# A change to a kernel

A Trainium2 kernel in Tile for eight cores. Each change is traced through the code before it is run; then its result is given, and at the end why.

## The inputs

From the reference program:

~~~python
D_MODEL = 1024
BATCH = 1
SEQ = 512
DEPTH = 1
N_HEADS = 16
N_KV_HEADS = 2
GROUP = N_HEADS // N_KV_HEADS
HEAD_DIM = 64
WINDOW = 128
BLOCK = 128
ATTN_SCALE = 1.0 / math.sqrt(HEAD_DIM)
NEG_INF = -1e30
POOL_WINDOWS = (2, 4, 8, 16)
N_POOL_GROUPS = len(POOL_WINDOWS)
POOL_GROUP = 128
POOL_W = N_POOL_GROUPS * POOL_GROUP
Q_W = N_HEADS * HEAD_DIM
KV_W = N_KV_HEADS * HEAD_DIM
IN_W = Q_W + 2 * KV_W + POOL_W + 2 * D_MODEL
SPLITS = (Q_W, Q_W + KV_W, Q_W + 2 * KV_W, Q_W + 2 * KV_W + POOL_W, Q_W + 2 * KV_W + POOL_W + D_MODEL)
PEER_HEADS = 8
N_KEYS = 128
N_EXPERTS = N_KEYS * N_KEYS
D_KEY = 256
D_HALF = D_KEY // 2
PEER_TOPK = 16
PEER_CHUNK = 128
EPS = 1e-5
kernel_name = 'hybrid_swa_pool_peer_block'
_drawn_inputs = setup_float32
def setup_float32(seed: int = 0) -> dict:
    key = jax.random.key(0)
    ks = jax.random.split(key, 16)
    f32 = jnp.float32
    L = DEPTH
    nrm = lambda k, shape, std: jax.random.normal(k, shape, f32) * std
    return {
        'x': jax.random.normal(ks[0], (BATCH, SEQ, D_MODEL), f32),
        'ln_mix_g': 1.0 + nrm(ks[1], (L, D_MODEL), 0.05),
        'w_in': nrm(ks[2], (L, D_MODEL, IN_W), D_MODEL ** -0.5),
        'b_in': nrm(ks[3], (L, IN_W), 0.02),
        'attn_sinks': nrm(ks[4], (L, N_HEADS), 0.5),
        'w_attn_up': nrm(ks[5], (L, Q_W, D_MODEL), Q_W ** -0.5),
        'w_pool_grp': nrm(ks[6], (L, N_POOL_GROUPS, POOL_GROUP, POOL_GROUP), POOL_GROUP ** -0.5),
        'pool_scale': 1.0 + nrm(ks[7], (L, POOL_W), 0.1),
        'w_pool_up': nrm(ks[8], (L, POOL_W, D_MODEL), POOL_W ** -0.5),
        'w_o': nrm(ks[9], (L, D_MODEL, D_MODEL), D_MODEL ** -0.5),
        'ln_ffn_g': 1.0 + nrm(ks[10], (L, D_MODEL), 0.05),
        'w_query': nrm(ks[11], (L, D_MODEL, PEER_HEADS * D_KEY), D_MODEL ** -0.5),
        'sub_keys': nrm(ks[12], (L, PEER_HEADS, 2, N_KEYS, D_HALF), D_HALF ** -0.5),
        'u_experts': nrm(ks[13], (L, N_EXPERTS, D_MODEL), D_MODEL ** -0.5),
        'v_experts': nrm(ks[14], (L, N_EXPERTS, D_MODEL), PEER_HEADS ** -0.5),
        'ln_final_g': 1.0 + nrm(ks[15], (D_MODEL,), 0.05),
    }
def setup_float32(seed=0):
    import zlib
    import numpy as np
    out = dict(_drawn_inputs(seed))
    spreads = {}
    factors = {'b_in': 2.749, 'attn_sinks': 8.0}
    for name, (base, spread) in spreads.items():
        noise = np.random.default_rng([zlib.crc32(name.encode()), seed]).standard_normal(out[name].shape)
        drawn = base * np.exp(spread * noise) if base else spread * noise
        out[name] = __import__('jax').numpy.asarray(drawn.astype(out[name].dtype))
    for name, factor in factors.items():
        out[name] = (out[name] * factor).astype(out[name].dtype)
    return out
def setup_inputs():
    return {k: jnp.asarray(v).astype(jnp.bfloat16) for k, v in setup_float32(0).items()}
~~~

## The kernel

This version passes the check below. Parts that the changes do not touch are left out, as marked.

~~~python
import math
import concourse.bass as bass
from concourse import mybir
BF = mybir.dt.bfloat16
F32 = mybir.dt.float32
I32 = mybir.dt.int32
OP = mybir.AluOpType
AF = mybir.ActivationFunctionType
AX = mybir.AxisListType
G8 = [list(range(8))]
MESH = ("core_a", "core_b", "hbm")
NEG = -1.0e30
def input_shard_spec():
    return {
        "w_query": (None, None, MESH),
        "sub_keys": (None, MESH, None, None, None),
        "u_experts": (None, MESH, None),
        "v_experts": (None, MESH, None),
    }
def kernel(tc, ins, outs):
    nc = tc.nc
    out = outs[0]
    V, A, P, T, S = nc.vector, nc.scalar, nc.gpsimd, nc.tensor, nc.sync
# ... lines 24 to 34 left out
    SYNC = mybir.DependencyInfo(mybir.DependencyClass.Sync, mybir.DependencyReason.DATA)
    def a2a(dst, src, pattern, stream, **kw):
        with tc.collective(replica_groups=G8, shared_outs=[dst], sems=1, stream=stream) as cc:
            (recv,) = cc.sems
            inc = cc.remote_dma_broadcast_einops(dst, src, remote_sem=recv, **{kw.pop("kind", "rearrange"): pattern}, **kw)
            cc.wait_inc(recv, inc, acquire=[dst])
    pid_s = S.partition_id()
    pid_v = V.partition_id()
    with tc.sbuf_pool(name="c", bufs=1) as C:
        hT = C.tile([128, 8, 64], F32, name="hT")
        hN = C.tile([64, 4, 2, 128], F32, name="hN")
        hR = C.tile([128, 2, 64, 4], F32, name="hR")
        gfin = C.tile([64, 256], F32, name="gfin")
        uT = C.tile([128, 16, 8, 128], BF, name="uT")
        skT = C.tile([128, 2, 128], BF, name="skT")
        xall = C.tile([128, 8, 8, 64], BF, name="xall")
        F_cm = tc.sbuf_pool(name="f", bufs=1)
        F = F_cm.__enter__()
        xt = F.tile([128, 4, 1024], BF, name="xt")
        for t in range(4):
            S.dma_start(out=xt[:, t, :], in_=x[t * 128:(t + 1) * 128, :])
        NR = 52
        rA = F.tile([NR, 128], BF, name="rA")
        A.dma_start(out=rA[0:8, :], in_=ins["ln_mix_g"][0].rearrange("(k p) -> k p", p=128))
        wz = F.tile([128, 8, 640], BF, name="wz")
# ... lines 60 to 69 left out
        brow = F.tile([1, 144], BF, name="brow")
        gf4 = F.tile([4, 256], BF, name="gf4")
# ... lines 72 to 79 left out
        S.dma_start(out=brow[0:1, 0:128], in_=b_in[0:1, bass.ds(grp * 128 + 1280, 128)])
        wg = F.tile([128, 128], BF, name="wg")
        S.dma_start(out=wg[:], in_=w_grp[bass.ds(grp, 1), :, :].rearrange("o p n -> (o p) n"))
        wpu = F.tile([128, 4, 1024], BF, name="wpu")
        S.dma_start(out=wpu[:], in_=w_pup.rearrange("(k p) n -> p k n", p=128))
        wau = F.tile([128, 8, 1024], BF, name="wau")
# ... lines 86 to 88 left out
        S.dma_start(out=gf4[:], in_=ins["ln_final_g"].rearrange("(q f) -> q f", f=256))
        xo = F.tile([64, 1024], BF, name="xo")
        S.dma_start(out=xo[:], in_=x[bass.ds(pid_s * 64, 64), :])
        wo = F.tile([128, 8, 1024], BF, name="wo")
        wo3 = w_o.rearrange("(k p) n -> p k n", p=128)
        held1, held2 = [], []
# ... lines 95 to 98 left out
        wq = C.tile([128, 8, 256], BF, name="wq")
        held1.append(S.dma_start(out=wq[:], in_=w_q.rearrange("(k p) n -> p k n", p=128)))
        sk = F.tile([128, 2, 128], BF, name="sk")
        held1.append(S.dma_start(out=sk[:], in_=sub_keys[0].rearrange("s k d -> k s d")))
        u3 = u_e.rearrange("(i p) d -> p i d", p=128)
        uns = []
        for b in range(8):
            un = F.tile([128, 2, 1024], BF, name="un", bufs=6)
            ld = S.dma_start(out=un[:], in_=u3[:, 2 * b:2 * b + 2, :])
            (held1 if b < 2 else held2).append(ld)
            uns.append(un)
        EN = mybir.EngineType
        with tc.psum_pool(name="pf", bufs=1) as PF, tc.manual_schedule(engines={EN.PE, EN.DVE, EN.Activation}):
            def zt(dtype=F32):
                return PF.tile([128, 512], F32, name="z", tag="z", bufs=4)
            def tt_(shape):
                return PF.tile(shape, BF, name="t", tag="t", bufs=2)
            def smt(shape, dt=F32):
                return PF.tile(shape, dt, name="sm", tag="sm", bufs=1)
            ones_bf = C.tile([128, 128], BF, name="ones_bf")
            P.memset(ones_bf[:], 1.0)
            wide = F.tile([128, 512], BF, name="wide")
            P.memset(wide[:], 0.0)
            id_bf = C.tile([128, 128], BF, name="id_bf")
            P.affine_select(id_bf[:], ones_bf[:], [[-1, 128]], OP.is_equal, 0.0, base=0, channel_multiplier=1)
            nhalf = C.tile([128, 1], F32, name="nhalf")
            P.memset(nhalf[:], -0.5)
            def warm(n):
                wps = smt([128, 512])
                for _ in range(n):
                    T.matmul(wps[:], ones_bf[:], wide[:], start=True, stop=True)
            xnT = F.tile([128, 8, 512], BF, name="xnT")
            gmix = F.tile([128, 8], BF, name="gmix")
            xns, rss = {}, {}
            warm(8)
            def sq(t):
                junk = F.tile([128, 1024], BF, name="junk", bufs=2)
                ss = F.tile([128, 1], F32, name="ss", bufs=4)
                A.activation(junk[:], xt[:, t, :], AF.Square, accum_out=ss[:])
                ms = F.tile([128, 1], F32, name="ms", bufs=4)
                P.tensor_scalar(ms[:], ss[:], 1.0 / 1024, 1e-5, OP.mult, OP.add)
                rss[t] = F.tile([128, 1], F32, name="rs", bufs=4)
                P.tensor_tensor(rss[t][:], ms[:], nhalf[:], OP.pow)
            def xn_(t):
                xns[t] = F.tile([128, 1024], BF, name="xn", bufs=3)
                V.tensor_scalar(xns[t][:], xt[:, t, :], rss[t][:], None, OP.mult)
            def xT_(t):
                tp = tt_([128, 8, 128])
                for k in range(8):
                    T.transpose(tp[:, k, :], xns[t][:, k * 128:(k + 1) * 128], id_bf[:])
                xns[t] = tp
            def ev(t):
                V.tensor_tensor(xnT[:, :, t * 128:(t + 1) * 128], xns[t][:], gmix[:].unsqueeze(2).to_broadcast([128, 8, 128]), OP.mult)
            gp_ = smt([128, 8], BF)
            T.transpose(gp_[:], rA[0:8, :], id_bf[0:8, 0:8])
            V.tensor_copy(gmix[:], gp_[:])
            with tc.high_priority():
                for t in range(4):
                    sq(t)
            xn_(0)
            xT_(0)
            xn_(1)
# ... lines 161 to 163 left out
            xn_(2)
            ev(1)
            warm(2)
            xT_(2)
            xn_(3)
            ev(2)
            warm(2)
            xT_(3)
            ev(3)
            warm(2)
            gcols = F.tile([128, NR], BF, name="gcols")
            cB = F.tile([128, 5], F32, name="cB")
            sink = F.tile([128, 2], F32, name="sink")
            sink16 = F.tile([128, 16], F32, name="sink16")
            gffn = gcols[:, 8:16]
            pscf = cB[:, 4:5]
            gq_ = smt([128, NR], BF)
            T.transpose(gq_[:], rA[:], id_bf[0:NR, 0:NR])
            V.tensor_copy(gcols[:], gq_[:])
            sps = smt([128, 16])
            T.matmul(sps[:], ones_bf[0:1, :], brow[0:1, 128:144], start=True, stop=True)
            V.tensor_copy(sink16[:], sps[:])
            V.tensor_copy(cB[:, 0:1], gcols[:, bass.ds(pid_v + 16, 1)])
            V.tensor_copy(cB[:, 1:2], gcols[:, bass.ds(pid_v // 4 + 50, 1)])
            V.tensor_copy(cB[:, 2:4], gcols[:, bass.ds(pid_v * 2 + 30, 2)])
            V.tensor_copy(cB[:, 4:5], gcols[:, bass.ds(pid_v // 2 + 46, 1)])
            V.tensor_copy(sink[:], sink16[:, bass.ds(pid_v * 2, 2)])
            bh = F.tile([128, 4], F32, name="bh")
            V.tensor_scalar(bh[:], cB[:, 0:4], 0.5, None, OP.mult)
            kT = F.tile([128, 640], BF, name="kT")
            P.memset(kT[:, 0:128], 0.0)
            vk = F.tile([128, 5, 64], BF, name="vk")
            P.memset(vk[:, 0, :], 0.0)
            mask = F.tile([128, 256], BF, name="mask")
# ... lines 198 to 200 left out
            mask0 = F.tile([128, 256], BF, name="mask0")
            P.tensor_copy(mask0[:, 128:256], mask[:, 128:256])
            P.memset(mask0[:, 0:128], NEG)
            pm = F.tile([128, 4, 2, 128], BF, name="pm")
            w4 = F.tile([128, 4], F32, name="w4")
# ... lines 206 to 210 left out
            tio = F.tile([128, 128], F32, name="tio")
            P.iota(tio[:], [[1, 128]], base=1, channel_multiplier=0, allow_small_or_imprecise_dtypes=True)
            ones_f = C.tile([128, 128], F32, name="ones_f")
            P.memset(ones_f[:], 1.0)
            id_f = C.tile([128, 128], F32, name="id_f")
            P.affine_select(id_f[:], ones_f[:], [[-1, 128]], OP.is_equal, 0.0, base=0, channel_multiplier=1)
            io7 = C.tile([128, 256], I32, name="io7")
            P.iota(io7[:], [[0, 2], [1, 128]], base=0, channel_multiplier=0)
            iob = C.tile([128, 128, 16], BF, name="iob")
            P.iota(iob[:], [[1, 128], [0, 16]], base=0, channel_multiplier=0, allow_small_or_imprecise_dtypes=True)
            bones = C.tile([64, 16, 4], F32, name="bones")
# ... lines 222 to 224 left out
            rep = C.tile([4, 16, 4], BF, name="rep")
            P.affine_select(rep[:], ones_bf[0:4, 0:64].rearrange("p (a b) -> p a b", b=4), [[0, 16], [-1, 4]], OP.is_equal, 0.0, base=0, channel_multiplier=1)
            def zmm(o):
                ps = zt()
                for k in range(8):
                    T.matmul(ps[:], wz[:, k, o:o + 128], xnT[:, k, :], start=(k == 0), stop=(k == 7))
                return ps
            zkv = zmm(128)
            A.activation(kT[0:64, 128:640], zkv[0:64, :], AF.Identity, bias=cB[0:64, 1:2])
            V.tensor_scalar(kT[64:128, 128:640], zkv[0:64, :], cB[0:64, 1:2], None, OP.add)
            vT = F.tile([128, 512], BF, name="vT")
            V.tensor_scalar(vT[64:128, :], zkv[64:128, :], cB[64:128, 1:2], None, OP.add)
            zq = zmm(0)
            qT = F.tile([128, 512], BF, name="qT")
            A.activation(qT[:], zq[:], AF.Identity, bias=cB[:, 0:1])
            vps = tt_([128, 4, 64])
            for b in range(4):
                T.transpose(vps[:, b, :], vT[64:128, b * 128:(b + 1) * 128], id_bf[64:128, 64:128])
            V.tensor_copy(vk[:, 1:5, :], vps[:])
            ops = PF.tile([128, 512], F32, name="ops", tag="o", bufs=1)
            so = F.tile([128, 8, 64], BF, name="so")
            U = {}
            def a_sc(u):
                bp, h = divmod(u, 2)
                hsl = slice(64 * h, 64 * h + 64)
                sp = zt()
                spv = sp[:].rearrange("p (b k) -> p b k", b=2)
                for c in range(2):
                    b = 2 * bp + c
                    T.matmul(spv[:, c, :], id_bf[:], (mask if b else mask0)[:], start=True, stop=False)
                    T.matmul(spv[:, c, :], qT[hsl, b * 128:(b + 1) * 128], kT[hsl, b * 128:b * 128 + 256], start=False, stop=True)
                mx = F.tile([128, 2], F32, name="mx", bufs=2)
                V.tensor_reduce(mx[:], spv, AX.X, OP.max)
                mm = F.tile([128, 2], F32, name="mm", bufs=2)
                V.tensor_scalar(mm[:], mx[:], 0.125, sink[:, h:h + 1], OP.mult, OP.max)
                nm = F.tile([128, 2], F32, name="nm", bufs=2)
                V.tensor_scalar(nm[:], mm[:], -1.0, None, OP.mult)
                U[u] = (spv, nm)
            def a_exp(u):
                h = u % 2
                spv, nm = U[u]
                es = F.tile([128, 2], F32, name="es", bufs=2)
                pr = F.tile([128, 2, 256], BF, name="pr", bufs=2)
                sm = F.tile([128, 2], F32, name="sm", bufs=2)
                for c in range(2):
                    A.activation(pr[:, c, :], spv[:, c, :], AF.Exp, bias=nm[:, c:c + 1], scale=0.125, accum_out=sm[:, c:c + 1])
                A.activation(es[:], nm[:], AF.Exp, bias=sink[:, h:h + 1])
                U[u] = (es, pr, sm)
            def a_nrm(u):
                es, pr, sm = U[u]
                V.tensor_tensor(sm[:], sm[:], es[:], OP.add)
                rc = F.tile([128, 2], F32, name="rc", bufs=2)
                V.reciprocal(rc[:], sm[:])
                for c in range(2):
                    V.tensor_scalar(pr[:, c, :], pr[:, c, :], rc[:, c:c + 1], None, OP.mult)
            def a_T(u):
                es, pr, sm = U[u]
                pt = tt_([128, 2, 2, 128])
                for c in range(2):
                    for kb in range(2):
                        T.transpose(pt[:, c, kb, :], pr[:, c, kb * 128:(kb + 1) * 128], id_bf[:])
                pT = F.tile([128, 2, 2, 128], BF, name="pT", bufs=2)
                V.tensor_copy(pT[:], pt[:])
                U[u] = pT
            def a_pv(u):
                bp, h = divmod(u, 2)
                hsl = slice(64 * h, 64 * h + 64)
                pT = U[u]
                for c in range(2):
                    b = 2 * bp + c
                    for kb in range(2):
                        T.matmul(ops[hsl, b * 128:(b + 1) * 128], vk[:, b + kb, :], pT[:, c, kb, :], start=(kb == 0), stop=(kb == 1))
            s1 = F.tile([128, 8, 3, 64], BF, name="s1")
            pms = F.tile([128, 3, 128], BF, name="pms")
            invs = F.tile([128, 512], F32, name="invs")
            def pool_consts():
                gv = pid_v // 2
                wcol = F.tile([128, 1], F32, name="wcol")
                V.tensor_copy(wcol[:], w4[:, bass.ds(gv, 1)])
                V.tensor_copy(pms[:, 0:2, :], pm[:, bass.ds(gv, 1), :, :].rearrange("p o a b -> p (o a) b"))
                cnt = F.tile([128, 128], F32, name="cnt")
                V.tensor_scalar(cnt[:], tio[:], wcol[:], None, OP.min)
                dg = F.tile([128, 128], BF, name="dg")
                V.tensor_tensor(dg[:], cnt[:], id_bf[:], OP.mult)
                dg2 = F.tile([128, 128], BF, name="dg2")
                V.tensor_scalar(dg2[:], id_bf[:], wcol[:], None, OP.mult)
                V.reciprocal(invs[:, 0:16], cnt[:, 0:16])
                V.tensor_tensor(pms[:, 2, :], pms[:, 1, :], dg[:], OP.subtract)
                V.tensor_copy(invs[:, 16:512], invs[:, 15:16].to_broadcast([128, 496]))
                V.tensor_tensor(pms[:, 1, :], pms[:, 1, :], dg2[:], OP.subtract)
            pzs = F.tile([128, 4, 128], BF, name="pzs")
            def p_z():
                pz = zt()
                for t in range(4):
                    for k in range(8):
                        T.matmul(pz[:, t * 128:(t + 1) * 128], xnT[:, k, t * 128:(t + 1) * 128], wz[:, k, 256:384], start=(k == 0), stop=False)
                    T.matmul(pz[:, t * 128:(t + 1) * 128], ones_bf[0:1, :], brow[0:1, 0:128], start=False, stop=True)
                A.copy(pzs[:].rearrange("p a b -> p (a b)"), pz[:])
            plT = F.tile([128, 512], BF, name="plT")
            def p_band():
                pp = zt()
                for t in range(4):
                    if t:
                        T.matmul(pp[:, t * 128:(t + 1) * 128], pzs[:, t - 1, :], pms[:, 0, :], start=True, stop=False)
                        T.matmul(pp[:, t * 128:(t + 1) * 128], pzs[:, t, :], pms[:, 1, :], start=False, stop=True)
                    else:
                        T.matmul(pp[:, 0:128], pzs[:, 0, :], pms[:, 2, :], start=True, stop=True)
                V.tensor_tensor(plT[:], pp[:], invs[:], OP.mult)
            def p_grp():
                yg = zt()
                T.matmul(yg[:], wg[:], plT[:], start=True, stop=True)
                A.activation(s1[:, :, 0, :], yg[:].rearrange("p (s t) -> p s t", s=8), AF.Copy, scale=pscf)
            def gate(g):
                zg = zmm(384 + 128 * g)
                A.activation(s1[:, :, 1 + g, :], zg[:].rearrange("p (s t) -> p s t", s=8), AF.Tanh, bias=bh[:, 2 + g:3 + g], scale=0.5)
            a_sc(0)
            a_sc(1)
            a_exp(0)
            a_exp(1)
            p_z()
            pool_consts()
            a_nrm(0)
            a_sc(2)
            a_exp(2)
            a_T(0)
            a_nrm(1)
            gate(0)
            a_pv(0)
            a_T(1)
            a_sc(3)
            a_exp(3)
# ... lines 356 to 359 left out
            p_grp()
            gate(1)
            a_pv(2)
            a_nrm(3)
            a_T(3)
            a_pv(3)
            last = V.tensor_copy(so[:].rearrange("p s t -> p (s t)"), ops[:])
            for ld in held1:
                tc.add_manual_dep(ld.ins, last.ins.name, SYNC, reason="loads behind the exchange")
            r1 = F.tile([128, 8, 192], BF, name="r1")
            a2a(r1[:], s1[:].rearrange("p s a t -> p s (a t)"), "R p S f -> S p R f", "f")
            ro = F.tile([128, 8, 64], BF, name="ro")
            a2a(ro[:], so[:], "R p S f -> S p R f", "f")
            xop = tt_([128, 8, 64])
            for k in range(8):
                T.transpose(xop[:, k, :], xo[:, k * 128:(k + 1) * 128], id_bf[0:64, 0:64])
            xoT = F.tile([128, 8, 64], F32, name="xoT")
            A.copy(xoT[:], xop[:])
            u_done = [0]
            def u_tr(n):
                for _ in range(n):
                    i = u_done[0]
                    u_done[0] += 1
                    up = PF.tile([128, 8, 128], BF, name="up", tag="t", bufs=2)
                    for k in range(8):
                        T.transpose(up[:, k, :], uns[i // 2][:, i % 2, k * 128:(k + 1) * 128], id_bf[:])
                    if i % 2:
                        A.copy(uT[:, i, :, :], up[:])
                    else:
                        V.tensor_copy(uT[:, i, :, :], up[:])
# ... lines 390 to 394 left out
            mB = F.tile([128, 8, 64], BF, name="mB")
            V.scalar_tensor_tensor(mB[:].rearrange("p (c a) t -> p c a t", a=2), r1v[:, 4:8, 1:3, :], 1.0, yp[:].rearrange("p (c a t) -> p c a t", c=4, a=2), OP.add, OP.mult)
            ya = zt()
            for ct in range(8):
                for c in range(8):
                    T.matmul(ya[:, ct * 64:(ct + 1) * 64], wau[:, c, ct * 128:(ct + 1) * 128], ro[:, c, :], start=(c == 0), stop=(c == 7))
            mA = F.tile([128, 8, 64], BF, name="mA")
            V.scalar_tensor_tensor(mA[:].rearrange("p (c a) t -> p c a t", a=2), r1v[:, 0:4, 1:3, :], 1.0, ya[:].rearrange("p (c a t) -> p c a t", c=4, a=2), OP.add, OP.mult)
            mg = F.tile([128, 8, 64], BF, name="mg")
            V.tensor_tensor(mg[:], mA[:], mB[:], OP.add)
            hs = F.tile([128, 8, 64], BF, name="hs")
            hg = F.tile([128, 8, 64], F32, name="hg")
            for hf in range(2):
                hp_ = zt()
                for c4 in range(4):
                    ct = 4 * hf + c4
                    for c in range(8):
                        T.matmul(hp_[:, c4 * 64:(c4 + 1) * 64], wo[:, c, ct * 128:(ct + 1) * 128], mg[:, c, :], start=(c == 0), stop=(c == 7))
                sl = slice(4 * hf, 4 * hf + 4)
                V.scalar_tensor_tensor(hT[:, sl], hp_[:, 0:256].rearrange("p (c t) -> p c t", c=4), 0.5, xoT[:, sl], OP.mult, OP.add)
                A.activation(hs[:, sl], hT[:, sl], AF.Square)
                V.tensor_tensor(hg[:, sl], hT[:, sl], gffn[:, sl].unsqueeze(2).to_broadcast([128, 4, 64]), OP.mult)
            nps = smt([64, 1])
            for k in range(8):
                T.matmul(nps[:], hs[:, k, :], ones_bf[:, 0:1], start=(k == 0), stop=(k == 7))
            hms = F.tile([64, 1], F32, name="hms")
            V.tensor_scalar(hms[:], nps[:], 1.0 / 1024, 1e-5, OP.mult, OP.add)
            hrs = F.tile([64, 1], F32, name="hrs")
            P.tensor_tensor(hrs[:], hms[:], nhalf[0:64, :], OP.pow)
            dgr = F.tile([64, 64], F32, name="dgr")
            V.tensor_scalar(dgr[:], id_f[0:64, 0:64], hrs[:], None, OP.mult)
            u_tr(1)
            rb = zt()
            T.matmul(rb[:, 0:64], ones_f[0:64, :], dgr[:], start=True, stop=True)
            x2 = F.tile([128, 8, 64], BF, name="x2")
            last = V.tensor_tensor(x2[:], hg[:], rb[:, 0:64].unsqueeze(1).to_broadcast([128, 8, 64]), OP.mult)
            a2a(xall[:].rearrange("p r k t -> p r (k t)"), x2[:].rearrange("p k t -> p (k t)"), "R p f -> S p R f", "f", kind="repeat")
            for ld in held2:
                tc.add_manual_dep(ld.ins, last.ins.name, SYNC, reason="loads behind the exchange")
# ... lines 434 to 439 left out
            A.copy(gfin[:], gps[0:64, 0:256])
            A.copy(hR[:], hT[:].rearrange("p (q a) t -> p a t q", a=2))
            u_tr(15)
        F_cm.__exit__(None, None, None)
        with tc.psum_pool(name="pb", bufs=1, reuse_waits="tile") as PB, tc.sbuf_pool(name="b", bufs=1, reuse_waits="tile") as B:
            v3 = v_e.rearrange("(i p) d -> p i d", p=128)
            vns = []
            for b in range(4):
                vn = B.tile([128, 4, 1024], BF, name="vn%d" % b)
                S.dma_start(out=vn[:], in_=v3[:, 4 * b:4 * b + 4, :])
                vns.append(vn)
            def at():
                return PB.tile([128, 512], F32, name="a", tag="a", bufs=4)
            def st(shape, dt=F32):
                return PB.tile(shape, dt, name="s", tag="s", bufs=2)
            qh = B.tile([128, 2, 4, 8, 16], BF, name="qh")
            def q_half(s):
                qp = at()
                for k in range(8):
                    T.matmul(qp[:], wq[:, k, s * 128:(s + 1) * 128], xall[:, :, k, :], start=(k == 0), stop=(k == 7))
                o_, i_ = qh[:, s].rearrange("p m r t -> p r m t"), qp[:].rearrange("p (r m t) -> p r m t", r=8, m=4)
                if s == 0:
                    V.tensor_copy(o_, i_)
                else:
                    A.copy(o_, i_)
            gl = B.tile([128, 16, 512], BF, name="gl")
            glv = gl[:].rearrange("p i (r m t) -> p i r m t", r=8, m=4)
            def u_tile(i):
                ap = at()
                for k in range(8):
                    T.matmul(ap[:], uT[:, i, k, :], xall[:, :, k, :], start=(k == 0), stop=(k == 7))
                A.activation(gl[:, i, :], ap[:], AF.Gelu)
            def scores(m):
                ps = st([128, 2, 128])
                for s in range(2):
                    T.matmul(ps[:, s, :], qh[:, s, m].rearrange("p r t -> p (r t)"), skT[:, s, :], start=True, stop=True)
                return ps
            def topk(m, ps):
                pk = B.tile([128, 2, 128], I32, name="pk", bufs=2)
                V.scalar_tensor_tensor(pk[:], ps[:].bitcast(I32), -128, io7[:].rearrange("p (s k) -> p s k", s=2), OP.bitwise_and, OP.bitwise_or)
                pkf = pk[:].bitcast(F32)
                top = B.tile([128, 2, 16], F32, name="top", bufs=2)
                tmp = B.tile([128, 2, 128], F32, name="tmp", bufs=2)
                for s in range(2):
                    V.max(top[:, s, 0:8], pkf[:, s, :])
                for s in range(2):
                    V.match_replace(tmp[:, s, :], top[:, s, 0:8], pkf[:, s, :], -3.0e38)
                for s in range(2):
                    V.max(top[:, s, 8:16], tmp[:, s, :])
                ti = top[:].bitcast(I32)
                ij = B.tile([128, 2, 16], I32, name="ij", bufs=2)
                V.tensor_scalar(ij[:, 0, :], ti[:, 0, :], 127, 7, OP.bitwise_and, OP.logical_shift_left)
                V.tensor_scalar(ij[:, 1, :], ti[:, 1, :], 127, None, OP.bitwise_and)
                cs = B.tile([128, 100], F32, name="cs", bufs=2)
                ci = B.tile([128, 100], I32, name="ci", bufs=2)
                for (dst, src, op) in ((cs, top, OP.add), (ci, ij, OP.bitwise_or)):
                    for (o, a0, na, nb) in ((0, 0, 4, 16), (64, 4, 12, 3)):
                        V.tensor_tensor(dst[:, o:o + na * nb].rearrange("p (a b) -> p a b", a=na),
                                        src[:, 0, a0:a0 + na].unsqueeze(2).to_broadcast([128, na, nb]),
                                        src[:, 1, 0:nb].unsqueeze(1).to_broadcast([128, na, nb]), op)
                cp = B.tile([128, 100], I32, name="cp", bufs=2)
                V.scalar_tensor_tensor(cp[:], cs[:].bitcast(I32), -16384, ci[:], OP.bitwise_and, OP.bitwise_or)
                cpf = cp[:].bitcast(F32)
                fin = B.tile([128, 16], F32, name="fin", bufs=2)
                tmp2 = B.tile([128, 100], F32, name="tmp2", bufs=2)
                V.max(fin[:, 0:8], cpf)
                nm = B.tile([128, 1], F32, name="nm2", bufs=2)
                V.match_replace(tmp2[:], fin[:, 0:8], cpf, -3.0e38)
                V.tensor_scalar(nm[:], fin[:, 0:1], -0.5, None, OP.mult)
                V.max(fin[:, 8:16], tmp2[:])
                th = B.tile([128, 16], F32, name="th", bufs=2)
                A.activation(th[:], fin[:], AF.Tanh, bias=nm[:], scale=0.5)
                fi = fin[:].bitcast(I32)
                se = B.tile([128, 2, 16], I32, name="se", bufs=2)
                V.tensor_scalar(se[:, 0, :], fi, 7, 127, OP.logical_shift_right, OP.bitwise_and)
                V.tensor_scalar(se[:, 1, :], fi, 127, None, OP.bitwise_and)
                sel = B.tile([128, 3, 16], BF, name="sel", bufs=2)
                V.tensor_copy(sel[:, 0:2, :], se[:])
                dn = B.tile([128, 16], F32, name="dn", bufs=2)
                V.tensor_scalar(dn[:], th[:], -1.0, 1.0, OP.mult, OP.add)
                V.reciprocal(dn[:], dn[:])
                ee = B.tile([128, 16], F32, name="ee", bufs=2)
                es = B.tile([128, 1], F32, name="es2", bufs=2)
                V.scalar_tensor_tensor(ee[:], th[:], 1.0, dn[:], OP.add, OP.mult, accum_out=es[:])
                V.reciprocal(es[:], es[:])
                V.tensor_scalar(sel[:, 2, :], ee[:], es[:], None, OP.mult)
                sr = B.tile([16, 3, 8, 16], BF, name="sr", bufs=2)
                a2a(sr[:], sel[:], "R (S t) a k -> S t a R k", "sel")
                return sr
            def g_onehots(m, sr):
                sp = st([128, 3, 16], BF)
                for a in range(3):
                    T.transpose(sp[:, a, :], sr[:, a].rearrange("p r k -> p (r k)"), id_bf[0:16, 0:16])
                sc = B.tile([128, 3, 16], BF, name="sc", bufs=2)
                V.tensor_copy(sc[:], sp[:])
                oi = B.tile([128, 128, 16], BF, name="oi", bufs=2)
                wj = B.tile([128, 128, 16], BF, name="wj", bufs=2)
                def row(a):
                    return sc[:, a, :].unsqueeze(1).to_broadcast([128, 128, 16])
                V.tensor_tensor(wj[:], iob[:], row(1), OP.is_equal)
                V.tensor_tensor(oi[:], iob[:], row(0), OP.is_equal)
                V.tensor_tensor(wj[:], wj[:], row(2), OP.mult)
                return oi, wj
            gst = {}
            def g_part(m, oi, wj, qs):
                if m not in gst:
                    gst[m] = B.tile([128, 8, 16, 16], BF, name="gs", bufs=2)
                gsv = gst[m][:].rearrange("p s i t -> p t (s i)")
                for q in qs:
                    gp = PB.tile([128, 4, 128], F32, name="g", tag="g", bufs=2)
                    for tt in range(4):
                        t = 4 * q + tt
                        T.matmul(gp[:, tt, :], wj[:, :, t], oi[:, :, t], start=True, stop=True)
                    A.copy(gsv[:, 4 * q:4 * q + 4, :], gp[:])
            def g_send(m):
                gr = B.tile([128, 8, 256], BF, name="gr", bufs=2)
                a2a(gr[:], gst[m][:].rearrange("p s i t -> p s (i t)"), "R p S f -> S p R f", "g")
                return gr
            hhs = {}
            def hh_part(m, gr, i0, n):
                if m not in hhs:
                    hhs[m] = B.tile([128, 16, 8, 16], BF, name="hh", bufs=2)
                V.tensor_tensor(hhs[m][:, i0:i0 + n], glv[:, i0:i0 + n, :, m, :],
                                gr[:].rearrange("p r (i t) -> p i r t", i=16)[:, i0:i0 + n], OP.mult)
            vps_ = {}
            def v_mm(m, d, i0, n):
                if i0 == 0:
                    vps_[m, d] = at()
                yp_ = vps_[m, d]
                for i in range(i0, i0 + n):
                    T.matmul(yp_[:], hhs[m][:, i].rearrange("p r t -> p (r t)"), vns[i // 4][:, i % 4, d * 512:(d + 1) * 512], start=(i == 0), stop=(i == 15))
            def v_ev(m, d, ys):
                yp_ = vps_[m, d]
                if d == 0:
                    A.copy(ys[:, 0:512], yp_[:])
                else:
                    V.tensor_copy(ys[:, 512:768], yp_[:, 0:256])
                    A.copy(ys[:, 768:1024], yp_[:, 256:512])
            def y_send(m, ys):
                yr = B.tile([64, 8, 256], BF, name="yr", bufs=2)
                a2a(yr[:], ys[:], "R (S t) (q f) -> S (t q) R f", "y", sizes={"q": 4, "t": 16})
                return yr
            TS = {}
            def tail_a(m, yr):
                zp = st([64, 256])
                for r in range(8):
                    T.matmul(zp[:], id_bf[0:64, 0:64], yr[:, r, :], start=(r == 0), stop=(r == 7))
                z = B.tile([64, 256], F32, name="zz", bufs=2)
                V.tensor_tensor(z[:], zp[:], hN[:, m].rearrange("p a f -> p (a f)"), OP.add)
                jk = B.tile([64, 256], BF, name="jk", bufs=2)
                ss = B.tile([64, 1], F32, name="ss3", bufs=2)
                A.activation(jk[:], z[:], AF.Square, accum_out=ss[:])
                zg = B.tile([64, 256], F32, name="zg", bufs=2)
                V.tensor_tensor(zg[:], z[:], gfin[:], OP.mult)
                TS[m] = (zg, ss)
            def tail_b(m):
# ... lines 596 to 598 left out
                ms = B.tile([64, 1], F32, name="ms3", bufs=2)
                V.tensor_scalar(ms[:], bp[:], 1e-5, None, OP.add)
                rs = B.tile([64, 1], F32, name="rs3", bufs=2)
                P.tensor_tensor(rs[:], ms[:], nhalf[0:64, 0:1], OP.pow)
                oo = B.tile([64, 256], BF, name="oo", bufs=2)
                V.tensor_scalar(oo[:], zg[:], rs[:], None, OP.mult)
                og = B.tile([64, 8, 256], BF, name="og", bufs=2)
                a2a(og[:], oo[:], "R p f -> S p R f", "o", kind="repeat")
                S.dma_start(out=out[0].flatten().rearrange("(r m p f) -> m p r f", r=8, m=4, p=64)[m], in_=og[:])
            def h_rows(m):
                hps = st([64, 2, 128])
                for a in range(2):
                    T.transpose(hps[:, a, :], hR[:, a, 16 * m:16 * m + 16, :].rearrange("p t q -> p (t q)"), id_f[:])
                A.copy(hN[:, m], hps[:])
            with tc.manual_schedule(engines={EN.PE, EN.DVE, EN.Activation}):
                q_half(0)
                q_half(1)
                u_tile(0)
                sc0 = scores(0)
                sc1 = scores(1)
                u_tile(1)
                u_tile(2)
                sr0 = topk(0, sc0)
                u_tile(3)
                u_tile(4)
                sr1 = topk(1, sc1)
                sc2 = scores(2)
                u_tile(5)
                oh0 = g_onehots(0, sr0)
                u_tile(6)
                u_tile(7)
                sc3 = scores(3)
                g_part(0, *oh0, (0, 1))
                u_tile(8)
# ... lines 633 to 635 left out
                oh1 = g_onehots(1, sr1)
                u_tile(9)
                u_tile(10)
                g_part(1, *oh1, (0, 1))
                u_tile(11)
                g_part(1, *oh1, (2, 3))
# ... lines 642 to 646 left out
                hh_part(0, gr0, 0, 4)
# ... lines 648 to 658 left out
                yss = [B.tile([128, 1024], BF, name="ys", bufs=2) for _ in range(1)]
# ... lines 660 to 674 left out
                for m in range(1, 4):
                    ys = B.tile([128, 1024], BF, name="ys", bufs=2)
# ... lines 677 to 689 left out
~~~

## The check

Each version is built for the chip and then run in the instruction-level simulator with its race detector on. The run must end, and the outputs must be finite and agree with the reference within bounds. A version can fail by a data race, a semaphore race, a deadlock, NaN or inf, wrong values, a read of memory that it has not written, or a refusal by the build. The simulator fills memory that was never written with NaN and refuses most reads of bytes that still belong to an earlier tile. Tile gives a tile its slot at its first write; tiles of one tag take their slots in the order in which the code first writes them, while other ready work may be reordered; a deadlock over slots is found when the kernel is built.

## Change 1, to the kernel above

~~~diff
--- before.py
+++ after.py
@@ -102,13 +102,16 @@
         held1.append(S.dma_start(out=sk[:], in_=sub_keys[0].rearrange("s k d -> k s d")))
         u3 = u_e.rearrange("(i p) d -> p i d", p=128)
         uns = []
+        NU1 = 3
         for b in range(8):
-            un = F.tile([128, 2, 1024], BF, name="un", bufs=6)
+            un = C.tile([128, 2, 1024], BF, name="uv", bufs=8)
             ld = S.dma_start(out=un[:], in_=u3[:, 2 * b:2 * b + 2, :])
-            (held1 if b < 2 else held2).append(ld)
+            (held1 if b < NU1 else held2).append(ld)
             uns.append(un)
         EN = mybir.EngineType
-        with tc.psum_pool(name="pf", bufs=1) as PF, tc.manual_schedule(engines={EN.PE, EN.DVE, EN.Activation}):
+        with tc.psum_pool(name="pf", bufs=1) as PF:
+            ms1 = tc.manual_schedule(engines={EN.PE, EN.DVE, EN.Activation, EN.Pool})
+            ms1.__enter__()
             def zt(dtype=F32):
                 return PF.tile([128, 512], F32, name="z", tag="z", bufs=4)
             def tt_(shape):
@@ -118,7 +121,7 @@
             ones_bf = C.tile([128, 128], BF, name="ones_bf")
             P.memset(ones_bf[:], 1.0)
             wide = F.tile([128, 512], BF, name="wide")
-            P.memset(wide[:], 0.0)
+            V.memset(wide[:], 0.0)
             id_bf = C.tile([128, 128], BF, name="id_bf")
             P.affine_select(id_bf[:], ones_bf[:], [[-1, 128]], OP.is_equal, 0.0, base=0, channel_multiplier=1)
             nhalf = C.tile([128, 1], F32, name="nhalf")
@@ -132,7 +135,7 @@
             xns, rss = {}, {}
             warm(8)
             def sq(t):
-                junk = F.tile([128, 1024], BF, name="junk", bufs=2)
+                junk = F.tile([128, 1024], BF, name="junk", bufs=1)
                 ss = F.tile([128, 1], F32, name="ss", bufs=4)
                 A.activation(junk[:], xt[:, t, :], AF.Square, accum_out=ss[:])
                 ms = F.tile([128, 1], F32, name="ms", bufs=4)
@@ -152,9 +155,8 @@
             gp_ = smt([128, 8], BF)
             T.transpose(gp_[:], rA[0:8, :], id_bf[0:8, 0:8])
             V.tensor_copy(gmix[:], gp_[:])
-            with tc.high_priority():
-                for t in range(4):
-                    sq(t)
+            for t in range(4):
+                sq(t)
             xn_(0)
             xT_(0)
             xn_(1)
@@ -163,33 +165,23 @@
             xT_(1)
             xn_(2)
             ev(1)
-            warm(2)
-            xT_(2)
-            xn_(3)
-            ev(2)
-            warm(2)
-            xT_(3)
-            ev(3)
-            warm(2)
+            warm(1)
             gcols = F.tile([128, NR], BF, name="gcols")
             cB = F.tile([128, 5], F32, name="cB")
             sink = F.tile([128, 2], F32, name="sink")
             sink16 = F.tile([128, 16], F32, name="sink16")
             gffn = gcols[:, 8:16]
             pscf = cB[:, 4:5]
+            xT_(2)
             gq_ = smt([128, NR], BF)
             T.transpose(gq_[:], rA[:], id_bf[0:NR, 0:NR])
+            xn_(3)
+            ev(2)
             V.tensor_copy(gcols[:], gq_[:])
-            sps = smt([128, 16])
-            T.matmul(sps[:], ones_bf[0:1, :], brow[0:1, 128:144], start=True, stop=True)
-            V.tensor_copy(sink16[:], sps[:])
+            V.tensor_copy(cB[:, 1:2], gcols[:, bass.ds(pid_v // 4 + 50, 1)])
             V.tensor_copy(cB[:, 0:1], gcols[:, bass.ds(pid_v + 16, 1)])
-            V.tensor_copy(cB[:, 1:2], gcols[:, bass.ds(pid_v // 4 + 50, 1)])
-            V.tensor_copy(cB[:, 2:4], gcols[:, bass.ds(pid_v * 2 + 30, 2)])
-            V.tensor_copy(cB[:, 4:5], gcols[:, bass.ds(pid_v // 2 + 46, 1)])
-            V.tensor_copy(sink[:], sink16[:, bass.ds(pid_v * 2, 2)])
-            bh = F.tile([128, 4], F32, name="bh")
-            V.tensor_scalar(bh[:], cB[:, 0:4], 0.5, None, OP.mult)
+            xT_(3)
+            ev(3)
             kT = F.tile([128, 640], BF, name="kT")
             P.memset(kT[:, 0:128], 0.0)
             vk = F.tile([128, 5, 64], BF, name="vk")
@@ -224,23 +216,55 @@
             P.affine_select(bones[:], bones[:], [[4, 16], [0, 4]], OP.is_ge, 0.0, base=3, channel_multiplier=-1)
             rep = C.tile([4, 16, 4], BF, name="rep")
             P.affine_select(rep[:], ones_bf[0:4, 0:64].rearrange("p (a b) -> p a b", b=4), [[0, 16], [-1, 4]], OP.is_equal, 0.0, base=0, channel_multiplier=1)
+            ms1.__exit__(None, None, None)
+            ms2 = tc.manual_schedule(engines={EN.PE, EN.DVE, EN.Activation})
+            ms2.__enter__()
             def zmm(o):
                 ps = zt()
                 for k in range(8):
                     T.matmul(ps[:], wz[:, k, o:o + 128], xnT[:, k, :], start=(k == 0), stop=(k == 7))
                 return ps
-            zkv = zmm(128)
-            A.activation(kT[0:64, 128:640], zkv[0:64, :], AF.Identity, bias=cB[0:64, 1:2])
-            V.tensor_scalar(kT[64:128, 128:640], zkv[0:64, :], cB[0:64, 1:2], None, OP.add)
+            def zhalf(ps, o, h):
+                for k in range(8):
+                    T.matmul(ps[:, 256 * h:256 * h + 256], wz[:, k, o:o + 128], xnT[:, k, 256 * h:256 * h + 256], start=(k == 0), stop=(k == 7))
             vT = F.tile([128, 512], BF, name="vT")
-            V.tensor_scalar(vT[64:128, :], zkv[64:128, :], cB[64:128, 1:2], None, OP.add)
-            zq = zmm(0)
             qT = F.tile([128, 512], BF, name="qT")
-            A.activation(qT[:], zq[:], AF.Identity, bias=cB[:, 0:1])
             vps = tt_([128, 4, 64])
-            for b in range(4):
-                T.transpose(vps[:, b, :], vT[64:128, b * 128:(b + 1) * 128], id_bf[64:128, 64:128])
-            V.tensor_copy(vk[:, 1:5, :], vps[:])
+            def kv_ev(h):
+                sl = slice(256 * h, 256 * h + 256)
+                so_ = slice(128 + 256 * h, 384 + 256 * h)
+                A.activation(kT[0:64, so_], zkv[0:64, sl], AF.Identity, bias=cB[0:64, 1:2])
+                V.tensor_scalar(kT[64:128, so_], zkv[0:64, sl], cB[0:64, 1:2], None, OP.add)
+                V.tensor_scalar(vT[64:128, sl], zkv[64:128, sl], cB[64:128, 1:2], None, OP.add)
+            def q_ev(h):
+                sl = slice(256 * h, 256 * h + 256)
+                A.activation(qT[:, sl], zq[:, sl], AF.Identity, bias=cB[:, 0:1])
+            def v_T(h):
+                for b in (2 * h, 2 * h + 1):
+                    T.transpose(vps[:, b, :], vT[64:128, b * 128:(b + 1) * 128], id_bf[64:128, 64:128])
+                V.tensor_copy(vk[:, 1 + 2 * h:3 + 2 * h, :], vps[:, 2 * h:2 * h + 2, :])
+            zkv = zt()
+            zq = zt()
+            zhalf(zkv, 128, 0)
+            kv_ev(0)
+            zhalf(zq, 0, 0)
+            q_ev(0)
+            sps = smt([128, 16])
+            T.matmul(sps[:], ones_bf[0:1, :], brow[0:1, 128:144], start=True, stop=True)
+            V.tensor_copy(sink16[:], sps[:])
+            V.tensor_copy(sink[:], sink16[:, bass.ds(pid_v * 2, 2)])
+            zhalf(zkv, 128, 1)
+            kv_ev(1)
+            zhalf(zq, 0, 1)
+            q_ev(1)
+            v_T(0)
+            v_T(1)
+            V.tensor_copy(cB[:, 2:4], gcols[:, bass.ds(pid_v * 2 + 30, 2)])
+            V.tensor_copy(cB[:, 4:5], gcols[:, bass.ds(pid_v // 2 + 46, 1)])
+            id2 = F.tile([128, 128], BF, name="id2")
+            V.tensor_scalar(id2[:], id_bf[:], 2.0, None, OP.mult)
+            bh = F.tile([128, 4], F32, name="bh")
+            V.tensor_scalar(bh[:], cB[:, 0:4], 0.5, None, OP.mult)
             ops = PF.tile([128, 512], F32, name="ops", tag="o", bufs=1)
             so = F.tile([128, 8, 64], BF, name="so")
             U = {}
@@ -337,30 +361,30 @@
             def gate(g):
                 zg = zmm(384 + 128 * g)
                 A.activation(s1[:, :, 1 + g, :], zg[:].rearrange("p (s t) -> p s t", s=8), AF.Tanh, bias=bh[:, 2 + g:3 + g], scale=0.5)
+            pool_consts()
             a_sc(0)
             a_sc(1)
             a_exp(0)
+            p_z()
             a_exp(1)
-            p_z()
-            pool_consts()
             a_nrm(0)
             a_sc(2)
+            a_nrm(1)
             a_exp(2)
+            gate(0)
             a_T(0)
-            a_nrm(1)
-            gate(0)
-            a_pv(0)
             a_T(1)
             a_sc(3)
+            a_pv(0)
             a_exp(3)
             p_band()
             a_pv(1)
             a_nrm(2)
             a_T(2)
+            gate(1)
+            a_nrm(3)
             p_grp()
-            gate(1)
             a_pv(2)
-            a_nrm(3)
             a_T(3)
             a_pv(3)
             last = V.tensor_copy(so[:].rearrange("p s t -> p (s t)"), ops[:])
@@ -373,17 +397,17 @@
             xop = tt_([128, 8, 64])
             for k in range(8):
                 T.transpose(xop[:, k, :], xo[:, k * 128:(k + 1) * 128], id_bf[0:64, 0:64])
-            xoT = F.tile([128, 8, 64], F32, name="xoT")
+            xoT = F.tile([128, 8, 64], BF, name="xoT")
             A.copy(xoT[:], xop[:])
             u_done = [0]
-            def u_tr(n):
+            def u_tr(n, pool=None, act=False):
                 for _ in range(n):
                     i = u_done[0]
                     u_done[0] += 1
-                    up = PF.tile([128, 8, 128], BF, name="up", tag="t", bufs=2)
+                    up = PF.tile([128, 8, 128], BF, name="up", tag="t", bufs=2) if pool is None else pool.tile([128, 8, 128], BF, name="s", tag="s", bufs=2)
                     for k in range(8):
                         T.transpose(up[:, k, :], uns[i // 2][:, i % 2, k * 128:(k + 1) * 128], id_bf[:])
-                    if i % 2:
+                    if act or i % 2 == 0:
                         A.copy(uT[:, i, :, :], up[:])
                     else:
                         V.tensor_copy(uT[:, i, :, :], up[:])
@@ -395,24 +419,30 @@
             mB = F.tile([128, 8, 64], BF, name="mB")
             V.scalar_tensor_tensor(mB[:].rearrange("p (c a) t -> p c a t", a=2), r1v[:, 4:8, 1:3, :], 1.0, yp[:].rearrange("p (c a t) -> p c a t", c=4, a=2), OP.add, OP.mult)
             ya = zt()
-            for ct in range(8):
-                for c in range(8):
-                    T.matmul(ya[:, ct * 64:(ct + 1) * 64], wau[:, c, ct * 128:(ct + 1) * 128], ro[:, c, :], start=(c == 0), stop=(c == 7))
             mA = F.tile([128, 8, 64], BF, name="mA")
-            V.scalar_tensor_tensor(mA[:].rearrange("p (c a) t -> p c a t", a=2), r1v[:, 0:4, 1:3, :], 1.0, ya[:].rearrange("p (c a t) -> p c a t", c=4, a=2), OP.add, OP.mult)
             mg = F.tile([128, 8, 64], BF, name="mg")
-            V.tensor_tensor(mg[:], mA[:], mB[:], OP.add)
             hs = F.tile([128, 8, 64], BF, name="hs")
             hg = F.tile([128, 8, 64], F32, name="hg")
             for hf in range(2):
-                hp_ = zt()
-                for c4 in range(4):
-                    ct = 4 * hf + c4
+                for ct in range(4 * hf, 4 * hf + 4):
                     for c in range(8):
-                        T.matmul(hp_[:, c4 * 64:(c4 + 1) * 64], wo[:, c, ct * 128:(ct + 1) * 128], mg[:, c, :], start=(c == 0), stop=(c == 7))
+                        T.matmul(ya[:, ct * 64:(ct + 1) * 64], wau[:, c, ct * 128:(ct + 1) * 128], ro[:, c, :], start=(c == 0), stop=(c == 7))
                 sl = slice(4 * hf, 4 * hf + 4)
-                V.scalar_tensor_tensor(hT[:, sl], hp_[:, 0:256].rearrange("p (c t) -> p c t", c=4), 0.5, xoT[:, sl], OP.mult, OP.add)
-                A.activation(hs[:, sl], hT[:, sl], AF.Square)
+                V.scalar_tensor_tensor(mA[:, sl].rearrange("p (c a) t -> p c a t", a=2), r1v[:, 2 * hf:2 * hf + 2, 1:3, :], 1.0,
+                                       ya[:, 256 * hf:256 * hf + 256].rearrange("p (c a t) -> p c a t", c=2, a=2), OP.add, OP.mult)
+                V.tensor_tensor(mg[:, sl], mA[:, sl], mB[:, sl], OP.add)
+            hp_ = zt()
+            T.matmul(hp_[:], id2[:], xoT[:].rearrange("p c t -> p (c t)"), start=True, stop=False)
+            for ch in range(2):
+                for ct in range(8):
+                    for c in range(4 * ch, 4 * ch + 4):
+                        T.matmul(hp_[:, ct * 64:(ct + 1) * 64], wo[:, c, ct * 128:(ct + 1) * 128], mg[:, c, :], start=False, stop=(ct == 7 and c == 7))
+            for hf in range(2):
+                sl = slice(4 * hf, 4 * hf + 4)
+                V.tensor_scalar(hT[:, sl], hp_[:, 256 * hf:256 * hf + 256].rearrange("p (c t) -> p c t", c=4), 0.5, None, OP.mult)
+                A.activation(hs[:, sl], hp_[:, 256 * hf:256 * hf + 256].rearrange("p (c t) -> p c t", c=4), AF.Square, scale=0.5)
+            for hf in range(2):
+                sl = slice(4 * hf, 4 * hf + 4)
                 V.tensor_tensor(hg[:, sl], hT[:, sl], gffn[:, sl].unsqueeze(2).to_broadcast([128, 4, 64]), OP.mult)
             nps = smt([64, 1])
             for k in range(8):
@@ -423,7 +453,7 @@
             P.tensor_tensor(hrs[:], hms[:], nhalf[0:64, :], OP.pow)
             dgr = F.tile([64, 64], F32, name="dgr")
             V.tensor_scalar(dgr[:], id_f[0:64, 0:64], hrs[:], None, OP.mult)
-            u_tr(1)
+            u_tr(2, act=True)
             rb = zt()
             T.matmul(rb[:, 0:64], ones_f[0:64, :], dgr[:], start=True, stop=True)
             x2 = F.tile([128, 8, 64], BF, name="x2")
@@ -439,14 +469,15 @@
             T.matmul(gps[0:64, 0:256], rep[:].rearrange("p a b -> p (a b)"), gf4[:], start=True, stop=True)
             A.copy(gfin[:], gps[0:64, 0:256])
             A.copy(hR[:], hT[:].rearrange("p (q a) t -> p a t q", a=2))
-            u_tr(15)
+            u_tr(4)
+            ms2.__exit__(None, None, None)
         F_cm.__exit__(None, None, None)
         with tc.psum_pool(name="pb", bufs=1, reuse_waits="tile") as PB, tc.sbuf_pool(name="b", bufs=1, reuse_waits="tile") as B:
             v3 = v_e.rearrange("(i p) d -> p i d", p=128)
             vns = []
-            for b in range(4):
-                vn = B.tile([128, 4, 1024], BF, name="vn%d" % b)
-                S.dma_start(out=vn[:], in_=v3[:, 4 * b:4 * b + 4, :])
+            def v_load(b):
+                vn = C.tile([128, 2, 1024], BF, name="uv", bufs=8)
+                S.dma_start(out=vn[:], in_=v3[:, 2 * b:2 * b + 2, :])
                 vns.append(vn)
             def at():
                 return PB.tile([128, 512], F32, name="a", tag="a", bufs=4)
@@ -473,10 +504,10 @@
                 ps = st([128, 2, 128])
                 for s in range(2):
                     T.matmul(ps[:, s, :], qh[:, s, m].rearrange("p r t -> p (r t)"), skT[:, s, :], start=True, stop=True)
-                return ps
-            def topk(m, ps):
-                pk = B.tile([128, 2, 128], I32, name="pk", bufs=2)
+                pk = B.tile([128, 2, 128], I32, name="pk", bufs=4)
                 V.scalar_tensor_tensor(pk[:], ps[:].bitcast(I32), -128, io7[:].rearrange("p (s k) -> p s k", s=2), OP.bitwise_and, OP.bitwise_or)
+                return pk
+            def topk(m, pk):
                 pkf = pk[:].bitcast(F32)
                 top = B.tile([128, 2, 16], F32, name="top", bufs=2)
                 tmp = B.tile([128, 2, 128], F32, name="tmp", bufs=2)
@@ -567,7 +598,7 @@
                     vps_[m, d] = at()
                 yp_ = vps_[m, d]
                 for i in range(i0, i0 + n):
-                    T.matmul(yp_[:], hhs[m][:, i].rearrange("p r t -> p (r t)"), vns[i // 4][:, i % 4, d * 512:(d + 1) * 512], start=(i == 0), stop=(i == 15))
+                    T.matmul(yp_[:], hhs[m][:, i].rearrange("p r t -> p (r t)"), vns[i // 2][:, i % 2, d * 512:(d + 1) * 512], start=(i == 0), stop=(i == 15))
             def v_ev(m, d, ys):
                 yp_ = vps_[m, d]
                 if d == 0:
@@ -611,39 +642,55 @@
                     T.transpose(hps[:, a, :], hR[:, a, 16 * m:16 * m + 16, :].rearrange("p t q -> p (t q)"), id_f[:])
                 A.copy(hN[:, m], hps[:])
             with tc.manual_schedule(engines={EN.PE, EN.DVE, EN.Activation}):
+                def ut():
+                    if u_done[0] < 16:
+                        u_tr(1, PB)
                 q_half(0)
                 q_half(1)
+                ut()
                 u_tile(0)
                 sc0 = scores(0)
+                u_tile(1)
                 sc1 = scores(1)
-                u_tile(1)
                 u_tile(2)
+                ut()
                 sr0 = topk(0, sc0)
                 u_tile(3)
+                ut()
                 u_tile(4)
+                ut()
                 sr1 = topk(1, sc1)
+                u_tile(5)
                 sc2 = scores(2)
-                u_tile(5)
+                ut()
                 oh0 = g_onehots(0, sr0)
                 u_tile(6)
-                u_tile(7)
+                ut()
                 sc3 = scores(3)
                 g_part(0, *oh0, (0, 1))
-                u_tile(8)
+                u_tile(7)
+                ut()
                 sr2 = topk(2, sc2)
                 g_part(0, *oh0, (2, 3))
                 gr0 = g_send(0)
+                u_tile(8)
+                ut()
                 oh1 = g_onehots(1, sr1)
                 u_tile(9)
+                ut()
                 u_tile(10)
+                ut()
                 g_part(1, *oh1, (0, 1))
                 u_tile(11)
+                ut()
                 g_part(1, *oh1, (2, 3))
                 gr1 = g_send(1)
                 sr3 = topk(3, sc3)
                 oh2 = g_onehots(2, sr2)
                 u_tile(12)
                 u_tile(13)
+                for b in range(8):
+                    v_load(b)
                 hh_part(0, gr0, 0, 4)
                 hh_part(0, gr0, 4, 4)
                 g_part(2, *oh2, (0, 1))
~~~

### Trace

1. The hunks in order.
 - `un` moves from F (6 slots) to C tag `uv` (8 slots); three loads are held behind `so` instead of two.
 - `ms1` adds Pool to the manual order; `wide` is filled by V; `junk` drops to one slot; `high_priority` goes.
 - The prologue is reordered: `gq_`, the `cB` columns, `xT_(2)`, `xT_(3)`.
 - K, V and q are computed in halves (banks `zkv`, `zq`); `sps`, `sink`, `bh` move down; `id2` is new.
 - The attention, pool and gate calls are reordered.
 - `xoT` becomes bf16; `u_tr` takes a pool and `act`.
 - `mA`/`mg` are halved; `hp_` becomes one bank seeded by `id2`·`xoT`.
 - u transposes split as 2, then 4, then `ut()` from PB tag `s`.
 - `vn` becomes 8 tiles in `uv`; `pk` moves into `scores` with 4 slots.

2. Space. Does C plus F still fit? C in bytes: hT 2048, hN 4096, hR 2048, gfin 1024, uT 32768, skT 512, xall 8192, wq 4096, the small constants 7072 (`iob` 4096, `io7` 1024 and others). That is 61856, and `uv` adds 8 × 4096 = 32768, giving 94624. F:
 - Through `wo`: xt 8192, rA 256, wz 10240, brow 288, gf4 512, wg 256, wpu 8192, wau 16384, xo 2048, wo 16384: 62752.
 - sk, wide, xnT, gmix, junk 2048, the statistics and xn 6144: 81088.
 - gcols through tio: 86880.
 - vT, qT, so, id2, bh, statistics, pr, pT: 94720.
 - s1, pms, invs, wcol, cnt, dg, dg2, pzs, plT: 103712.
 - r1, ro, xoT, mB, mA, mg, hs, hg, the tail and x2: 116320.

 The total is 210944. The Trainium skill's SBUF page gives about 208 KiB usable. The printed tiles fit with about 1,900 bytes left. Omitted lines could hold another F tile; they are not guessed at. In the later phase B loses 32 KiB of `vn` and gains 2 KiB of `pk`; no pressure there.

3. Prologue. Does manual Pool order block anything? Pool runs `ones_bf`, `id_bf`, `nhalf`, then `ms` and `rs` for t = 0..3, each waiting only for its A Square, then the constants. A's Squares need only `xt` and the one `junk` slot, released by the previous Square. V does `wide` first, before PE's `warm(8)` reads it. `xn_(3)` takes `xn` slot 0 after `xT_(0)`; `xT_(2)` waits for `ev(0)`, whose line falls in the omitted 161-163; `xT_(3)` waits for `ev(1)`, earlier on V. The `sm` bank passes from `warm(1)` to `gq_` (read by `gcols`) to `sps`. Nothing waits on a later instruction.

4. Halved K/V. `zhalf(zkv,128,0)` opens and closes columns 0:256; `zhalf(zkv,128,1)` starts again in the same bank. Does the second start destroy the first half? The Trainium skill's PSUM page says a start clears bits, not data, and the first half is already finished. `kv_ev(0)` reads that bank before the second half is written; Tile orders two engines in a bank. `so_` is 128:384 then 384:640, so `kT` is covered. `v_T` writes `vk` 1:3 and 3:5. `cB[:,0:2]` is written in the prologue before `kv_ev` and `q_ev`.

5. Moved readers. `sink` comes before `a_sc`. `cB[:,2:4]` and `cB[:,4:5]` precede `bh`, `gate` and `p_grp`. `pool_consts` is now first; `w4`, `pm`, `tio` come from the earlier section. All writers precede their readers.

6. Slots in the attention part. `z` runs zkv 0, zq 1, sc0 2, sc1 3, p_z 0, sc2 1, gate0 2, sc3 0, band 3, gate1 1, grp 2. gate0 needs `a_exp(0)`, sc3 needs p_z's `A.copy`, band needs `a_exp(1)`, gate1 needs `a_exp(2)`, grp needs gate0's Tanh; each is earlier in the code.
 `pr` has two slots: does `a_exp(2)` hang, since `a_T(0)`, the last reader of pr0, follows it? A stops at `a_exp(2)`. PE goes on: sc2, gate(0)'s matmuls (slot 2 is free after `a_exp(0)`), then `a_T(0)`, needing `a_nrm(0)` on V and a `t` slot freed by `ev(3)`. V's work before that, sc2's statistics and `a_nrm(1)`, needs only `a_exp(0)` and `a_exp(1)`. None needs A beyond `a_exp(1)`, so `a_T(0)` runs and A resumes. For `a_exp(3)`, `a_T(1)` is already earlier. `pT` third use follows `a_pv(0)`.

7. `hp_`. `T.matmul(hp_[:], id2[:], xoT..., start=True)` covers all 512 columns × 128 partitions, setting every bit. The following 64 matmuls use start=False, so each adds; ch 0 takes c 0..3, ch 1 takes c 4..7, eight per column block. Is the missing stop on ct 0..6 harmful? The skill's PSUM page says that flag has no observable effect on hardware; here the last matmul into the bank (ct 7, c 7) has stop=True. The value is 2x + Wm; times 0.5 gives Wm/2 + x, as the old formula did. `xoT` in bf16 holds transposed bf16 x exactly. The Square with scale 0.5 gives the same hT². `mA` with `r1v[:, 2*hf:2*hf+2]` matches blocks 4hf..4hf+3. V and A read one bank, which Tile serialises.

8. u transposes. `u_tr(2)` does i = 0,1 (`uns[0]`); `u_tr(4)` does 2..5. Then `ut()`: 6 before `u_tile(0)`, 7 after tile 2, 8 after 3, 9 after 4, 10 after sc2, 11 after tile 6, 12 after 7, 13 after 8, 14 after 9, 15 after 10; the one after tile 11 is a no-op. Every `u_tile(i)` comes after its `u_tr`: 11 before tile 11, 13 before tile 13. The first load needed before x2 is `uns[0]`, in held1; held2 begins at b = 3 and waits for x2, which uses none of those.

9. `uv` reuse. v tile b takes the slot of un b, whose readers are transposes 2b and 2b+1; all 16 are written before the loop after `u_tile(13)`. `uns` lives in C, so F's exit does not free it. `v_load` precedes the first `hh_part`, which must precede any `v_mm`. `vns[i // 2][:, i % 2]` addresses the eight 2-row-block tiles with i = 15 giving tile 7, half 1. The later `og` store on S lies behind loads whose waits are on earlier PE work.

10. PB tag `s`. Each `up` is 128 × 8 × 128 bf16 = 2 KiB, one bank; 4 + 2 + 2 banks in all. Order: up6, sc0, sc1, up7, up8, up9, sc2, up10, sp0, up11, sc3. Scores are drained by `pk` at once, so no score bank is held across `ut()`. Odd copies run on V and even ones on A, each earlier than the tile needing the slot. Four `pk` slots serve four scores without reuse. The bitwise op reads one PSUM tensor plus SBUF `io7`, as before.

11. Weighing. No fault was followed to a failure. The narrowest point is SBUF in the first phase, about 1,900 bytes under the limit on the printed tiles. The riskiest new access is the v load into `uv`, closed by all sixteen u transposes preceding `for b in range(8): v_load(b)` and Tile's release wait. The forecast is a pass; a space refusal from an unseen tile is the main alternative.

Verdict before the run: it passes the check (chance of passing: 80 in 100).

### Result

The version passed the check.

## Why change 1 passed

A near version deadlocked:

~~~text
concourse.bass_interp.DeadlockException: Deadlock detected!
Tile uv_1489 (needed by I-1490, InstDMACopy from kernel.py::479) is waiting for a slot of tag 'uv' (without tag= or offset=, a tile's tag is its name) of pool 'c' (bufs=8); all of that tag's slots are held by uv_1483, uv_1485, uv_1487, uv_157, uv_159, uv_161, uv_163, uv_165.
Tile s_990 (needed by I-991, InstMatmult from kernel.py::407) is waiting for a slot of tag 's' (without tag= or offset=, a tile's tag is its name) of pool 'pb' (bufs=2); all of that tag's slots are held by s_964, s_977.
If the tiles on a line above must be live at the same time, raise bufs= for their tag or give some of them another tag.
[cut]
~~~

From that version to this one (the hunks that bear on the fault; 3 others are left out):

~~~diff
--- before.py
+++ after.py
@@ -504,8 +505,8 @@
                 for s in range(2):
                     T.matmul(ps[:, s, :], qh[:, s, m].rearrange("p r t -> p (r t)"), skT[:, s, :], start=True, stop=True)
-                return ps
-            def topk(m, ps):
-                pk = B.tile([128, 2, 128], I32, name="pk", bufs=2)
+                pk = B.tile([128, 2, 128], I32, name="pk", bufs=4)
                 V.scalar_tensor_tensor(pk[:], ps[:].bitcast(I32), -128, io7[:].rearrange("p (s k) -> p s k", s=2), OP.bitwise_and, OP.bitwise_or)
+                return pk
+            def topk(m, pk):
                 pkf = pk[:].bitcast(F32)
                 top = B.tile([128, 2, 16], F32, name="top", bufs=2)
~~~

The likeliest place to break was PB tag `s`, with two slots for the new `up` tiles and the score tiles alike. `scores` now contains `V.scalar_tensor_tensor(pk[:], ps[:].bitcast(I32), ...)`, so each score bank is read out on V before any later `ut()`; the kept copy is `pk`, in SBUF with `bufs=4`.

In the near version `scores` returned `ps`, and that read stood inside `topk`. By the printed order `scores(0)` and `scores(1)` hold both slots when the `ut()` for i = 7 wants one; the message's numbers fit this. Each tile and each instruction takes one number, so with `sc0` at s_964, its two matmuls and the ten numbers of `u_tile(1)` put `sc1` at s_977, and two matmuls and the ten of `u_tile(2)` put the `up` tile at s_990. i = 7 is odd, so its copy is `V.tensor_copy(uT[:, i, :, :], up[:])`, ahead of `topk(0, sc0)` in V's manual order. PE waits for a score slot, the slot waits for V's `pk` read, and that waits behind the copy of the tile PE cannot write.

The `uv` line follows from this: uv_1483, uv_1485 and uv_1487 took the slots of `uns[0..2]`; the other five held are `uns[3..7]`, and uv_1489 waits for the first of them, `uns[3]`, still needed for i = 7.

The rule comes from the message: a tile waits while all its tag's slots are held. In the original kernel `up` used PF's tag `t`, and no `up` tile stood between the scores and `topk`.

On a chip. No chip run of this version is shown, and a pass in the simulator leaves that open.

The trace in hindsight. Step 10 decided it: "no score bank is held across `ut()`". Recounted, its order up6, sc0, sc1, up7, up8, up9, sc2, up10, sp0, up11, sc3 matches the calls, and even copies go to A, odd to V. Step 2 recounts to 94624 + 116320 = 210944, about 1,900 below the about 212,800 usable. Step 8's sixteen transposes and step 7's 64 added matmuls also recount. 

Step 2's space total, step 3's `ev(0)`, step 5's `w4` and step 9's order of `hh_part` before `v_mm` rest partly on left-out lines; the pass settles that the space suffices and that no hang arises in this build and run. The trace named no second fault.

To carry over. When new tiles join a PSUM tag that already carries results read later, list the tag's first writes in code order and check, under a manual schedule, that the read freeing each slot is not queued behind an instruction that needs the waiting tile.
